# A change to a kernel

A Trainium2 kernel in Tile. Each change is traced through the code before it is run; then its result is given, and at the end why.

## The inputs

From the reference program:

~~~python
D_MODEL = 1024
BATCH = 1
SEQ = 512
DEPTH = 1
HG_HEADS = 8
HG_DK = 128
HG_DV = D_MODEL // HG_HEADS
HG_CHUNK = 32
NSA_HEADS = 8
NSA_GROUPS = 2
NSA_REP = NSA_HEADS // NSA_GROUPS
NSA_DK = 128
NSA_DV = 128
CMP_BLOCK = 32
CMP_STRIDE = 16
CMP_HIDDEN = 128
SLC_BLOCK = 64
SLC_TOPK = 16
WINDOW = 512
Q_BLOCK = 64
FORCE_SCORE = 1e4
REL_BUCKETS = 32
REL_MAX_DIST = 128
N_GROUPS = 4
EXP_PER_GROUP = 8
N_EXPERTS = N_GROUPS * EXP_PER_GROUP
TOPK_IN_GROUP = 2
D_EXPERT = D_MODEL // 2
MOE_BLOCK = 128
ALPHA = (2 * DEPTH) ** 0.25
BETA = (8 * DEPTH) ** -0.25
SPLITS = (HG_HEADS * HG_DK, HG_HEADS * HG_DK, HG_HEADS * HG_DV, HG_HEADS * HG_DV,
          NSA_HEADS * NSA_DK,
          NSA_GROUPS * NSA_DK, NSA_GROUPS * NSA_DV,
          NSA_GROUPS * NSA_DK, NSA_GROUPS * NSA_DV,
          NSA_GROUPS * NSA_DK, NSA_GROUPS * NSA_DV,
          3 * NSA_HEADS, D_MODEL, D_MODEL)
D_IN = sum(SPLITS)
kernel_name = 'hybrid_hgrn2_nsa_hmoe_block'
~~~

The reference program's inputs, by name, type and shape:

~~~text
x: float32 [1, 512, 1024]
c: float32 [1, 1024]
ada_w: float32 [1, 1024, 6144]
ada_b: float32 [1, 6144]
w_in: float32 [1, 1024, 8728]
b_in: float32 [1, 8728]
hg_lb_logits: float32 [2, 1024]
hg_norm_w: float32 [1, 1024]
cmp_pos_k: float32 [1, 32, 128]
cmp_w1_k: float32 [1, 4096, 128]
cmp_b1_k: float32 [1, 128]
cmp_w2_k: float32 [1, 128, 128]
cmp_pos_v: float32 [1, 32, 128]
cmp_w1_v: float32 [1, 4096, 128]
cmp_b1_v: float32 [1, 128]
cmp_w2_v: float32 [1, 128, 128]
rel_bias: float32 [8, 32]
w_br_hg: float32 [1, 1024, 1024]
w_br_nsa: float32 [1, 1024, 1024]
w_out: float32 [1, 1024, 1024]
ln1_g: float32 [1, 1024]
ln1_b: float32 [1, 1024]
router_grp_w: float32 [1, 1024, 4]
router_grp_b: float32 [1, 4]
router_exp_w: float32 [1, 1024, 32]
router_exp_b: float32 [1, 32]
exp_w1: float32 [1, 32, 1024, 512]
exp_w3: float32 [1, 32, 1024, 512]
exp_w2: float32 [1, 32, 512, 1024]
ln2_g: float32 [1, 1024]
ln2_b: float32 [1, 1024]
~~~

## The kernel

This version passes the check below. Parts that the changes do not touch are left out, as marked.

~~~python
import math
from contextlib import ExitStack
import numpy as np
import concourse.bass as bass
import concourse.tile as tile
from concourse import mybir
from concourse.bass import ds
from concourse._compat import with_exitstack
import concourse._compat as _compat
def _warn_once_fixed(msg, *args, **kwargs):
    pass
_compat.warn_once_per_call_stack = _warn_once_fixed
_compat.log.warn_once_per_call_stack = _warn_once_fixed
try:
    import concourse.bass as _b
    _b.log.warn_once_per_call_stack = _warn_once_fixed
except Exception:
    pass
F32 = mybir.dt.float32
F32R = mybir.dt.float32r
BF = mybir.dt.bfloat16
I32 = mybir.dt.int32
U32 = mybir.dt.uint32
AF = mybir.ActivationFunctionType
OP = mybir.AluOpType
AX = mybir.AxisListType
T, D = 512, 1024
NT = T // 128
KT = D // 128
HQ, HF, HI, HG, NQ = 0, 1024, 2048, 3072, 4096
KC, VC, KS, VS, KW, VW, NG, MGH, MGN = 5120, 5376, 5632, 5888, 6144, 6400, 6656, 6680, 7704
D_IN = 8728
NEG = -1e30
ALPHA = 2 ** 0.25
NE, FE = 32, 512
NOV = 20
SCALE = 128 ** -0.5
C_ID, C_TRI, C_IOTA, C_VAL, C_N = 0, 128, 256, 512, 513
# ... lines 39 to 55 left out
LOADS = [4, 4, 4, 4]
LN_D1, LN_D2 = 9000, 4500
MOD_F = 2
MOD_G = 2
SMALL = (8, 9)
PS_B = [0, 0]
SPREAD = [1, 1, 1, 13]
GK = 5
ORDER = [7, 0, 8, 1, 9, 2, 3, 10, 4, 5, 6]
ATT_D0, ATT_D1, ATT_D3 = 2500, [4500, 5000, 6500, 8000], 1300
CLOSE = [(0, "VV"), (2, "AVP"), (3, "AVP"), (1, "VV"), (4, "AVP"), (6, "AVP"), (5, "VV"), (7, "VV")]
class Weave:
    def __init__(self, cap=2):
        self.clk = 0.0
        self.cap = cap
        self.active = []
        self.pending = []
        self.done = set()
    def spawn(self, name, gen):
        self.pending.append((name, gen))
    def background(self, name, gen):
        self.active.append([self.clk, name, gen])
        self.cap += 1
    def fill(self):
        while len(self.active) < self.cap and self.pending:
            name, gen = self.pending.pop(0)
            self.active.append([self.clk, name, gen])
    def step(self, s):
        try:
            d = next(s[2])
            s[0] = self.clk + (d or 0.0)
        except StopIteration:
            self.active.remove(s)
            self.done.add(s[1])
            if s[1] == "late":
                self.cap -= 1
    def poll(self):
        while True:
            self.fill()
            ready = [s for s in self.active if s[0] <= self.clk]
            if not ready:
                return
            self.step(ready[0])
    def upto(self, name, there):
        while not there() and name not in self.done:
            while all(s[1] != name for s in self.active):
                name_, gen = self.pending.pop(0)
                self.active.append([self.clk, name_, gen])
            s = next(s for s in self.active if s[1] == name)
            self.clk = max(self.clk, s[0])
            self.step(s)
    def drain(self, names=None):
        while True:
            self.fill()
            left = {s[1] for s in self.active} | {n for n, _ in self.pending}
            if not left or (names is not None and not left & set(names)):
                return
            s = min(self.active, key=lambda x: x[0])
            self.clk = max(self.clk, s[0])
            self.step(s)
@with_exitstack
def hybrid_kernel(ctx, tc, a, out, dbg=None, stop=None):
    nc = tc.nc
    dbg = dbg or {}
    def probe(name, ap):
        if name in dbg:
            nc.gpsimd.dma_start(dbg[name], ap)
    ctx.enter_context(tc.manual_schedule())
    cp = ctx.enter_context(tc.tile_pool(name="cp", bufs=1))
    big = ctx.enter_context(tc.tile_pool(name="big", bufs=1))
    pp = ctx.enter_context(tc.tile_pool(name="pp", bufs=1, space=bass.MemoryType.PSUM))
    dr = ctx.enter_context(tc.tile_pool(name="dr", bufs=1, space=bass.MemoryType.DRAM))
    W = Weave()
    def Q(name, dt=F32):
        return big.tile([128, 1024], dt, name=name, tag="Q", bufs=36)
    def S(name, dt=F32):
        return big.tile([128, 512], dt, name=name, tag="S", bufs=24)
    def PS(name):
        return pp.tile([128, 512], F32, name=name, tag="ps", bufs=8)
    def small(name, w, dt=F32, bufs=2, tag=None):
        return cp.tile([128, w], dt, name=name, tag=tag or name, bufs=bufs)
    V, A, P_, PE = nc.vector, nc.scalar, nc.gpsimd, nc.tensor
    def mm(o, l, r, start, stop, pos=None):
        n = 1
        for st, c in r.ap[1:]:
            n *= c
        if r.dtype == F32:
            W.clk += max(110, 1.67 * n) if pos is None else max(54, 0.5 * n)
        elif r.dtype == F32R and n < 256:
            W.clk += 213
        else:
            W.clk += max(40, 0.42 * n)
        if pos is None:
            PE.matmul(o, l, r, start=start, stop=stop)
        else:
            PE.matmul(o, l, r, start=start, stop=stop, tile_position=pos)
    def tr(o, i, idn):
        W.clk += 107
        PE.transpose(o, i, idn)
# ... lines 155 to 161 left out
    cst = cp.tile([128, C_N], F32, name="cst")
# ... lines 163 to 180 left out
    ones = cp.tile([128, 128], F32, name="ones")
    V.memset(ones, 1.0)
    eps = cp.tile([128, 2], F32, name="eps")
# ... lines 184 to 198 left out
    def sigmoid(dst, src, nbias):
        A.activation(dst, src, AF.Exp, bias=nbias, scale=-1.0)
        A.activation(dst, dst, AF.Ln, bias=1.0)
        A.activation(dst, dst, AF.Exp, scale=-1.0)
# ... lines 203 to 207 left out
        def __init__(self, view, c0, n=256, kt=KT, raw=False, early=False):
            self.view, self.c0, self.n, self.kt, self.raw, self.early = view, c0, n, kt, raw, early
            self.kp = {128: 8, 256: 4, 280: 2}[n]
            self.np = kt // self.kp
            self.w, self.h, self.l = [], [], []
        def fetch1(self):
            kp, n, j = self.kp, self.n, len(self.w)
            w = Q("wst")[:, :kp * n].rearrange("p (k n) -> p k n", k=kp)
            nc.sync.dma_start(w, self.view[:, j * kp:(j + 1) * kp, self.c0:self.c0 + n])
            self.w.append(w)
        def fetch(self):
            while len(self.w) < self.np:
                self.fetch1()
        def split1(self, sub=None):
            kp, n, j = self.kp, self.n, len(self.h)
            wh = Q("wh", F32R)[:, :kp * n].rearrange("p (k n) -> p k n", k=kp)
            wl = Q("wl", F32R)[:, :kp * n].rearrange("p (k n) -> p k n", k=kp)
            if self.early:
                P_.tensor_mul(self.w[j], self.w[j], g1b[:, None, self.c0:self.c0 + n].to_broadcast([128, kp, n]))
            A.activation(wh, self.w[j], AF.Copy)
            (sub or V).tensor_sub(wl, self.w[j], wh.bitcast(F32))
            self.h.append(wh)
            self.l.append(wl)
        def split(self):
            while len(self.h) < self.np and not self.raw:
                self.split1()
        def H(self, k, c, m):
            return self.h[k // self.kp][:, k % self.kp, c:c + m]
        def L(self, k, c, m):
            return self.l[k // self.kp][:, k % self.kp, c:c + m]
    def three_k(ps, lh, ll, rh, rl, k, kt=KT):
        for j, (l, r) in enumerate(((lh, rh), (lh, rl), (ll, rh))):
            mm(ps, l(k), r(k), start=k == 0 and j == 0, stop=k == kt - 1 and j == 2)
    def proj_T(b, c, ps, sh=None, sl=None, ks=range(KT)):
        for k in ks:
            three_k(ps, lambda k: b.H(k, c, 128), lambda k: b.L(k, c, 128), sh or hh, sl or hl, k)
            if k % 2 == 1:
                yield
    def proj_tok(b, ps, i, sh=None, sl=None, n=None):
        sh, sl, n = sh or hh, sl or hl, n or b.n
        for k in range(KT):
            three_k(ps, lambda k: sh(k)[:, i * 128:(i + 1) * 128], lambda k: sl(k)[:, i * 128:(i + 1) * 128],
                    lambda k: b.H(k, 0, n), lambda k: b.L(k, 0, n), k)
            if k % 4 == 3:
                yield
    g1b = None
    def halves(name):
        q = [Q(name, F32R).rearrange("p (k t) -> p k t", k=2) for _ in range(4)]
        return lambda k: q[k // 2][:, k % 2, :]
# ... lines 257 to 275 left out
        for i, (b, body, pre) in enumerate(jobs):
# ... lines 277 to 291 left out
    def ada_fetch(c):
        t = []
        for s in range(2):
            u = []
            for j in range(2):
                w = Q("adaw").rearrange("p (k n) -> p k n", k=4)
                nc.sync.dma_start(w, ada[:, 4 * j:4 * j + 4, s * 1024 + c * 256:s * 1024 + (c + 1) * 256])
                u.append(w)
            t.append(u)
        adw.append(t)
# ... lines 302 to 314 left out
    cT = cp.tile([128, KT], F32, name="cT")
    ce = small("ce", KT, bufs=1)
    modb = cp.tile([128, 2, 8], F32, name="modb")
    def c_silu():
        sigmoid(ce, prow[:, 16:24], 0.0)
        V.tensor_mul(cT, ce, prow[:, 16:24])
        V.tensor_copy(modb[:, 0, :], prow[:, 0:8])
        V.tensor_scalar(modb[:, 1, :], prow[:, 8:16], 1.0, None, op0=OP.add)
    xT = [Q("xT").rearrange("p (k t) -> p k t", k=2) for _ in range(4)]
    stats = {}
    def x_norm(i):
        mv, rs = stats[i]
        V.scalar_tensor_tensor(rs[:, 1:2], mv[:, 0:1], -1.0, rs[:, 0:1], op0=OP.mult, op1=OP.mult)
        A.activation(xt[i], xt[i], AF.Identity, bias=rs[:, 1:2], scale=rs[:, 0:1])
    def x_transposed(i):
        for k4 in range(2):
            pt = PS("pxT")
            for k in range(4):
                tr(pt[:, k * 128:(k + 1) * 128], xt[i][:, (4 * k4 + k) * 128:(4 * k4 + k + 1) * 128], ident)
            src = pt.rearrange("p (k t) -> p k t", k=4)
            V.tensor_copy(xT[2 * k4][:, :, i * 128:(i + 1) * 128], src[:, 0:2])
            A.activation(xT[2 * k4 + 1][:, :, i * 128:(i + 1) * 128], src[:, 2:4], AF.Copy)
# ... lines 337 to 346 left out
    colT = cp.tile([128, 94], F32, name="colT")
    V.tensor_copy(colT, prow2[:, :94])
    b1k, b1v = colT[:, 92:93], colT[:, 93:94]
    ncolT = cp.tile([128, 68], F32, name="ncolT")
    V.tensor_scalar(ncolT, colT[:, :68], -1.0, None, op0=OP.mult)
    def bcol(off):
        j = off // 128 if off < 6656 else 52 + (off - MGH) // 128
        return colT[:, j:j + 1]
    def nbcol(off):
        j = off // 128 if off < 6656 else 52 + (off - MGH) // 128
        return ncolT[:, j:j + 1]
    hh = halves("hh")
    hl = halves("hl")
    modc = cp.tile([128, 2, 8], F32, name="modc")
# ... lines 361 to 366 left out
    def modulation(c):
        for k in range(4):
            for s in range(2):
                for j in range(2):
                    r = 64 * s + 32 * j
                    mm(pg[r:r + 32, 0:256], cT[:, 4 * j + k:4 * j + k + 1].to_broadcast([128, 32]), adw[c][s][j][:, k, :],
                       k == 0, k == 3, pos=(0, r))
        V.tensor_copy(mrow, pg[:, 0:256])
# ... lines 375 to 406 left out
    lb = cp.tile([128, 8], F32, name="lb")
    omlb = cp.tile([128, 8], F32, name="omlb")
    nomlb = cp.tile([128, 8], F32, name="nomlb")
# ... lines 410 to 420 left out
    mod_d = dr.tile([1, 4096], F32, name="mod_d")
# ... lines 422 to 446 left out
    ext_d = dr.tile([8, 640], F32, name="ext_d")
    ext2_d = dr.tile([8, 128, 640], F32, name="ext2_d")
# ... lines 449 to 457 left out
        def bkc(c, n, rows):
            j, o = divmod(c, 512)
            return bk[j][0:rows, o:o + n]
# ... lines 461 to 472 left out
    kcmp = cp.tile([128, 2, 32], F32, name="kcmp")
    V.memset(kcmp[:, :, 31:32], 0.0)
    vcmp = cp.tile([96, 2, 128], F32R, name="vcmp")
# ... lines 476 to 531 left out
    def key_out(ps, col, g, b):
        t = S("kf")
        V.tensor_scalar(t, ps, bcol(col + g * 128), None, op0=OP.add)
        s_ = slice(b * 512, (b + 1) * 512)
        o = g * 256 + b * 128
        A.activation(kTh[g][:, s_], t, AF.Copy)
        V.tensor_sub(kTl[g][:, s_], t, kTh[g][:, s_].bitcast(F32))
        A.activation(k0h[:, o:o + 128], kTh[g][:, b * 512:b * 512 + 128].bitcast(F32), AF.Copy)
        V.tensor_copy(k0l[:, o:o + 128], kTl[g][:, b * 512:b * 512 + 128].bitcast(F32))
# ... lines 541 to 545 left out
    def kw_job(b):
        for g in range(2):
            ps = PS("pk2")
            yield from proj_T(b, g * 128, ps)
            key_out(ps, KW, g, 1)
    vh = [Q("vth", F32R).rearrange("p (i d) -> p i d", i=NT) for _ in range(2)]
    vl = [Q("vtl", F32R).rearrange("p (i d) -> p i d", i=NT) for _ in range(2)]
    gts = cp.tile([128, NT, 24], F32, name="gts")
    def row_bias(col, n, name="hib"):
        bb = small(name, 280, bufs=1)
        P_.dma_start(bb[:, :n], a["b_in"][0:1, col:col + n].to_broadcast([128, n]))
        return bb
    def vs_job(col, q):
        def body(b):
            bb = row_bias(col, b.n)
            for i in range(NT):
                ps = PS("pvs")[:, :b.n]
                yield from proj_tok(b, ps, i)
                t = S("vf")
                V.tensor_add(t[:, :b.n], ps, bb[:, :b.n])
                A.activation(vh[q][:, i, :], t[:, 0:256], AF.Copy)
                V.tensor_sub(vl[q][:, i, :], t[:, 0:256], vh[q][:, i, :].bitcast(F32))
                if b.n > 256:
                    sigmoid(gts[:, i, :], t[:, 256:280], 0.0)
# ... lines 570 to 597 left out
    on = [Q("on").rearrange("p (k t) -> p k t", k=2) for _ in range(4)]
# ... lines 599 to 691 left out
    def hi_job(p):
        def body(b):
            bb = row_bias(HI + p * 256, 256)
            q = Q("v").rearrange("p (i d) -> p i d", i=NT)
            vpair[p] = q
            for i in range(NT):
                ps = PS("pv")[:, 0:256]
                yield from proj_tok(b, ps, i)
                V.tensor_add(q[:, i, :], ps, bb[:, 0:256])
        return body
    def sig_job(p, off, store):
        def body(b):
            for j in range(2):
                h = 2 * p + j
                ps = PS("psg")
                yield from proj_T(b, j * 128, ps)
                t = S("sg")
                sigmoid(t, ps, nbcol(off + h * 128))
                store[h] = t
                if off == HF:
                    hgrn_gates(h)
        return body
    def q_job(p):
        def body(b):
            for j in range(2):
                h = 2 * p + j
                ps = PS("pq")
                yield from proj_T(b, j * 128, ps)
                t = S("qin")
                V.scalar_tensor_tensor(t, ps, bcol(HQ + h * 128), gates[h][0], op0=OP.add, op1=OP.mult)
                pqs[h] = t
                W.spawn(f"hg{p}", hgrn(h))
        return body
    def c4(t):
        return t.rearrange("p (i c j) -> p i c j", i=NT, c=4)
    def bc32(f):
        return f.rearrange("p i c -> p (i c)").rearrange("p (n o) -> p n o", o=1).to_broadcast([128, 16, 32])
    def c16(t):
        return t.rearrange("p (n j) -> p n j", j=32)
# ... lines 731 to 825 left out
    ohh = lambda k: oh_[k // 2][0][:, k % 2, :]
    ohl = lambda k: oh_[k // 2][1][:, k % 2, :]
    onq = {}
    onh = lambda k: onq[k // 2][0][:, k % 2, :]
    onl = lambda k: onq[k // 2][1][:, k % 2, :]
    def on_split(hp):
        th, tl = Q("onh", F32R).rearrange("p (k t) -> p k t", k=2), Q("onl", F32R).rearrange("p (k t) -> p k t", k=2)
        A.activation(th, on[hp], AF.Copy)
        V.tensor_sub(tl, on[hp], th.bitcast(F32))
        onq[hp] = (th, tl)
        for j in range(2):
            probe(f"on{2 * hp + j}", on[hp][:, j, :])
        return
        yield
    def row_bc(name, ap):
        r = Q(name)
        P_.dma_start(r, ap.to_broadcast([128, 1024]))
        return r
    sm2 = cp.tile([128, 2, 8], F32, name="sm2")
    br = cp.tile([128, 36], F32, name="br")
    sel36 = cp.tile([128, 36], F32, name="sel36")
    V.tensor_add(sel36, ident[:, 0:36], ident[:, 64:100])
    l1g = l1b = wr = bfs = None
    def prep():
# ... lines 850 to 864 left out
        V.scalar_tensor_tensor(g1b, g1b, 1.0, gb, op0=OP.add, op1=OP.add)
# ... lines 866 to 869 left out
        V.tensor_tensor(wsv, wr, sm2[:, 0, :].rearrange("p (k o) -> p k o", o=1).to_broadcast([128, 8, 36]), op=OP.mult)
        V.tensor_reduce(wsh[:, 288:324].rearrange("p (n o) -> p n o", o=1), wsv.rearrange("p k n -> p n k"), axis=AX.X, op=OP.add)
        V.tensor_tensor(wr, wr, sm2[:, 1, :].rearrange("p (k o) -> p k o", o=1).to_broadcast([128, 8, 36]), op=OP.mult)
        V.memset(pk0[:, 288:320], 0.0)
        wr = pk0
        bfs = pk0[:, 320:512].bitcast(BF)
        V.memset(bfs[:, 0:128], 1.0)
        V.tensor_sub(bfs[:, 128:256], tri, ident)
# ... lines 878 to 884 left out
    for h in range(2):
        jobs.append((Block(wview, NQ + h * 128, 128), nq_job(h), ["bias"] if h == 0 else ["ck", "cv"]))
    def pair_jobs(p):
        return [(Block(wview, HI + p * 256), hi_job(p), None),
                (Block(wview, HF + p * 256), sig_job(p, HF, sigs), None),
                (Block(wview, HG + p * 256), sig_job(p, HG, sgs), None),
                (Block(wview, HQ + p * 256), q_job(p), None)]
    def spawn_job(f):
        def body(b):
            f()
            yield
        return (None, body, None)
    hj = [j for p in range(4) for j in pair_jobs(p)]
    for hp in range(4):
# ... lines 899 to 901 left out
        jobs += hj[n:n + SPREAD[hp]]
    jobs.insert(5, spawn_job(lambda: W.background("late", late_mod())))
    sgm = {}
    def gate_job(off, ft0):
        def body(b):
            for j in range(2):
                ps = PS("pmg")
                yield from proj_T(b, j * 128, ps)
                t = S("sgm")
                sigmoid(t, ps, nbcol(off + (ft0 + j) * 128))
                sgm[off, ft0 + j] = t
        return body
    mt = {}
    def br_job(off, ft0):
        def body(b):
            for j in range(2):
                ft = ft0 + j
                ps = PS("pbr")
                yield from proj_T(b, j * 128, ps, *((ohh, ohl) if off == MGH else (onh, onl)))
                t = sgm[off, ft]
                V.tensor_mul(t, t, ps)
                if off == MGH:
                    mt[ft] = t
                else:
                    V.tensor_add(t, t, mt[ft])
                    th, tl = S("mh", F32R), S("ml", F32R)
# ... lines 928 to 932 left out
    for off in (MGN, MGH):
        jobs += [(Block(wview, off + ft * 128), gate_job(off, ft), None) for ft in range(0, 8, 2)]
    jobs.append((None, spawn_job(lambda: W.spawn("prep", prep()))[1], ["late"]))
    jobs += [(Block(vbh, ft * 128), br_job(MGH, ft), ["hg0", "hg1", "hg2", "hg3"]) for ft in range(0, 8, 2)]
    jobs += [(None, lambda b, hp=hp: on_split(hp), [f"at{hp}"]) for hp in range(4)]
    jobs += [(Block(vbn, ft * 128), br_job(MGN, ft), ["prep"] if ft == 4 else None) for ft in range(0, 8, 2)]
    wo = [Block(vwo, c * 256, early=True) for c in range(4)]
    mh = lambda k: mt[k][0]
    ml = lambda k: mt[k][1]
    zs, l1st = {}, {}
    def x_rows(i):
        zs[i] = Q("z")
        l1st[i] = small("l1st", 24)
        A.dma_start(zs[i], x2[i * 128:(i + 1) * 128, :])
    def out_piece(b, i, q, width):
        z, o = zs[i], q * 256 % width
        if o == 0:
            out_ps[i] = PS("pyo")[:, 0:width]
        py = out_ps[i]
        yield from proj_tok(b, py[:, o:o + 256], i, mh, ml)
        if o + 256 == width:
            s_ = slice(q * 256 + 256 - width, q * 256 + 256)
            j = q * 256 // width
            V.scalar_tensor_tensor(z[:, s_], z[:, s_], ALPHA, py, op0=OP.mult, op1=OP.add)
            V.bn_stats(l1st[i][:, 6 * j:6 * j + 6], z[:, s_])
    out_ps = {}
    jobs.append((None, spawn_job(lambda: x_rows(0))[1], None))
    jobs += [(wo[q], lambda b, q=q: out_piece(b, 0, q, 512), None) for q in range(4)]
    run_jobs(jobs)
    W.drain()
# ... lines 963 to 973 left out
    gi = cp.tile([128, NT, 8], U32, name="gi")
    ei = cp.tile([128, NT, 8], U32, name="ei")
# ... lines 976 to 979 left out
    ef = cp.tile([128, 2, NT], F32, name="ef")
    pos = cp.tile([128, 2, NT], F32, name="pos")
    acc, xhh, xhl = [], [], []
    prk = PS("prk")
    lk = cp.tile([128, 7, 2, NT], F32, name="lk")
    capt, bst, far, ob, oslots, slots, slots0 = (lk[:, j] for j in range(7))
    hots0 = [S("pm", F32R).rearrange("p (i s) -> p i s", i=2) for _ in range(2)]
    pgx0, stage = [], {i: 0 for i in range(NT)}
    def gather_first(tiles, ks=range(8)):
        if not pgx0:
            pgx0.extend(PS("pgx").rearrange("p (k s) -> p k s", k=2) for _ in range(4))
        for k in ks:
            for i in tiles:
                for j, x in enumerate((xhh, xhl)):
                    mm(pgx0[k // 2][:, k % 2, :], x[i][:, k * 128:(k + 1) * 128], hots0[i // 2][:, i % 2, :],
                       i == 0 and j == 0 and k % 2 == 0, i == NT - 1 and j == 1 and k % 2 == 1)
    def ln(i, z, st):
        last = i == NT - 1
        mv, rs = layer_stats(z, "l1", st, later=True)
        V.scalar_tensor_tensor(z, z, mv[:, 0:1], l1g, op0=OP.subtract, op1=OP.mult)
        st = small("l2st", 12)
        for half in range(2):
            s_ = slice(half * 512, (half + 1) * 512)
            V.scalar_tensor_tensor(z[:, s_], z[:, s_], rs[:, 0:1], l1b[:, s_], op0=OP.mult, op1=OP.add)
            V.bn_stats(st[:, half * 6:(half + 1) * 6], z[:, s_])
        mv, rs = layer_stats(z, "l2", st, later=last)
        xh = Q("xh")
        xv, zv = xh.rearrange("p (k q) -> p q k", k=8), z.rearrange("p (q k) -> p q k", k=8)
        if last:
            for k4 in (0, 4):
                V.tensor_scalar(xv[:, :, k4:k4 + 4], zv[:, :, k4:k4 + 4], mv[:, 0:1], rs[:, 0:1], op0=OP.subtract, op1=OP.mult)
        else:
            A.activation(xv, zv, AF.Identity, bias=rs[:, 1:2], scale=rs[:, 0:1])
        probe(f"x1{i}", z)
# ... lines 1014 to 1017 left out
        for k4 in range(2):
# ... lines 1019 to 1022 left out
            t = S("h2T")
            if last and k4:
                V.tensor_copy(t, pt)
            else:
                A.activation(t, pt, AF.Copy)
            h2.append(t)
# ... lines 1029 to 1032 left out
        xhl.append(tl)
        ac = Q("acc")
        A.activation(ac, z, AF.Copy, scale=ALPHA)
        acc.append(ac)
        stage[i] = 2
        yield 700
# ... lines 1039 to 1071 left out
        V.tensor_tensor(t2, oh2[:, :, i, :], o[:, None, :].to_broadcast([128, 2, 32]), op=OP.mult)
        V.tensor_reduce(pos[:, :, i:i + 1], t2, axis=AX.X, op=OP.add)
        f_, s0 = far[:, :, i], slots0[:, :, i]
        V.tensor_scalar(f_, pos[:, :, i], 64.0, 1e5, op0=OP.is_ge, op1=OP.mult)
# ... lines 1076 to 1080 left out
    def expert_rows(name, e):
        if isinstance(e, int):
            return a[name][0, e].rearrange("(p k) n -> p (k n)", p=128)
        return a[name][0][ds(e, 1)].rearrange("e (p k) n -> p (e k n)", p=128)
    def load_unit(es, lo=0, hi=12, res=None, quarters=False):
        res = res or {n: [[] for _ in es] for n in ("exp_w1", "exp_w3", "exp_w2")}
        for t in range(lo, hi):
            name = ("exp_w1", "exp_w3", "exp_w2")[t // 4]
            for x, e in enumerate(es):
                j = t % 4
                src = expert_rows(name, e)
                if t in SMALL and isinstance(e, int) and e < 2:
                    w = [S("eh") for _ in range(2)]
                    for h in range(2):
                        nc.sync.dma_start(w[h], src[:, j * 1024 + h * 512:j * 1024 + (h + 1) * 512])
                    res[name][x].append(w)
                    continue
                w = Q("ew")
                if quarters and t >= 8:
                    nc.sync.dma_start(w.rearrange("p (k n) -> p k n", k=4),
                                      src.rearrange("p (k n) -> p k n", k=4)[:, :, j * 256:(j + 1) * 256])
                else:
                    nc.sync.dma_start(w, src[:, j * 1024:(j + 1) * 1024])
                res[name][x].append(w)
        return res
    w_first = load_unit((0, 1), 0, LOADS[0])
    for i in range(NT):
        if i:
            load_unit((0, 1), LOADS[i - 1], LOADS[i], w_first)
        width = 512 if i + 1 < NT else 256
        if i + 1 < NT:
            x_rows(i + 1)
# ... lines 1113 to 1120 left out
    for q in range(2):
        P_.dma_start(g2b[q], mod_d[0:1, 3072 + q * 512:3584 + q * 512].to_broadcast([128, 512]))
        P_.dma_start(g2t[q], a["ada_b"][0:1, 5120 + q * 512:5632 + q * 512].to_broadcast([128, 512]))
    W.upto("ln2", lambda: stage[2] >= 2)
    W.upto("ln3", lambda: stage[3] >= 1)
    W.upto("ln2", lambda: stage[2] >= 2.5)
    W.drain(["ln0", "ln1"])
    gather_first([0, 1])
    W.upto("ln2", lambda: stage[2] >= 3)
    W.upto("ln3", lambda: stage[3] >= 2)
    for q in range(2):
        P_.tensor_tensor(g2b[q], g2b[q], g2t[q], op=OP.add)
        P_.tensor_scalar(g2b[q], g2b[q], 1.0, None, op0=OP.add)
    W.drain(["ln2"])
    W.upto("ln3", lambda: stage[3] >= 3)
    gather_first([2], range(GK))
    W.drain()
    gather_first([2], range(GK, 8))
    load_unit((0, 1), 8, 12, w_first)
    gather_first([3])
    xe = [S("xe").rearrange("p (k s) -> p k s", k=2) for _ in range(4)]
    for k in range(8):
        o, s_ = xe[k // 2][:, k % 2, :], pgx0[k // 2][:, k % 2, :]
        if k // 2 % 2:
            V.tensor_scalar(o, s_, sm2[:, 1, k:k + 1], sm2[:, 0, k:k + 1], op0=OP.mult, op1=OP.add)
        else:
            A.activation(o, s_, AF.Identity, bias=sm2[:, 0, k:k + 1], scale=sm2[:, 1, k:k + 1])
    cw = cp.tile([128, 2, NT], F32, name="cw")
# ... lines 1149 to 1153 left out
    def rel_to(src, off):
        rel = small("rel", 8, bufs=4).rearrange("p (c i) -> p c i", c=2)
        V.tensor_scalar(rel, src, off, None, op0=OP.subtract)
        return rel
    def one_hots(rels):
        pm_ = [S("pm", F32R).rearrange("p (i s) -> p i s", i=2) for _ in range(2)]
        for i in range(NT):
            for j, rel in enumerate(rels):
                o = pm_[i // 2][:, i % 2, j * 128:(j + 1) * 128]
                te = small("te", 128)
                V.tensor_scalar(te, iota[:, 0:128], rel[:, 0, i:i + 1], None, op0=OP.is_equal)
                V.scalar_tensor_tensor(o, iota[:, 0:128], rel[:, 1, i:i + 1], te, op0=OP.is_equal, op1=OP.add)
        return pm_, len(rels)
    def gather(ph_):
        pm_, u = ph_
        xe = []
        for k in range(8):
            if k % 2 == 0:
                xe.append(S("xe").rearrange("p (k s) -> p k s", k=2))
            pgx = PS("pgx")[:, 0:128 * u]
            for i in range(NT):
                for j, x in enumerate((xhh, xhl)):
                    mm(pgx, x[i][:, k * 128:(k + 1) * 128], pm_[i // 2][:, i % 2, 0:128 * u], i == 0 and j == 0,
                       i == NT - 1 and j == 1)
            A.activation(xe[k // 2][:, k % 2, 0:128 * u], pgx, AF.Identity, bias=sm2[:, 0, k:k + 1], scale=sm2[:, 1, k:k + 1])
        return xe
    V.tensor_reduce(gs, eg, axis=AX.X, op=OP.add)
    V.tensor_scalar(den, dd, 1.0, None, op0=OP.add)
    V.tensor_mul(den, den, gs)
    V.reciprocal(den, den)
    V.tensor_copy(cw[:, 0, :], den[:, :, 0])
    V.tensor_mul(cw[:, 1, :], den[:, :, 0], dd[:, :, 0])
    probe("cw", cw)
    rels = {-2: rel_to(slots0, 0.0), -1: rel_to(slots0, 128.0)}
    ovf = cp.tile([128, 64], F32, name="ovf")
    ovi = cp.tile([128, 64], I32, name="ovi")
    def sort_experts():
        pcnt = PS("pcnt")
        for j in range(NT):
            mm(pcnt[:, 0:32], onesb, mb[:, j, :], j == 0, j == NT - 1)
        srt = S("srt")
        key, rk, base, cap_, t6, cnt = (srt[:, 32 * j:32 * j + 32] for j in range(6))
        V.tensor_copy(cnt, pcnt[:, 0:32])
        V.scalar_tensor_tensor(key, cnt, 32.0, iota[:, 0:32], op0=OP.mult, op1=OP.subtract)
        V.tensor_scalar(key[:, 0:4], iota[:, 0:4], -1.0, -100.0, op0=OP.mult, op1=OP.add)
        big2 = S("cmpm").bitcast(BF).rearrange("p (e f) -> p e f", e=32)
        V.tensor_tensor(big2, key[:, None, :].to_broadcast([128, 32, 32]),
                        key.rearrange("p (e o) -> p e o", o=1).to_broadcast([128, 32, 32]), op=OP.is_gt)
        V.tensor_reduce(rk.rearrange("p (e o) -> p e o", o=1), big2, axis=AX.X, op=OP.add)
        V.tensor_tensor(big2, rk[:, None, :].to_broadcast([128, 32, 32]),
                        iota[:, 0:32].rearrange("p (e o) -> p e o", o=1).to_broadcast([128, 32, 32]), op=OP.is_equal)
        V.tensor_tensor(big2, big2, iota[:, None, 0:32].to_broadcast([128, 32, 32]), op=OP.mult)
        V.tensor_reduce(ovf[:, 0:32].rearrange("p (j o) -> p j o", o=1), big2, axis=AX.X, op=OP.add)
        V.tensor_copy(ovi[:, 0:32], ovf[:, 0:32])
        t1 = S("t1")[:, :256].rearrange("p (c i e) -> p c i e", c=2, i=NT)
        def look(dst, table):
            V.tensor_tensor(t1, oh2, table[:, None, None, :].to_broadcast([128, 2, NT, 32]), op=OP.mult)
            V.tensor_reduce(dst.rearrange("p c (i o) -> p c i o", o=1), t1, axis=AX.X, op=OP.add)
        V.tensor_scalar(cap_, rk, 2.0, 64.0, op0=OP.is_lt, op1=OP.mult)
        V.tensor_scalar(t6, rk, 12.0, 32.0, op0=OP.is_lt, op1=OP.mult)
        V.tensor_add(cap_, cap_, t6)
        V.tensor_scalar(t6, rk, 28.0, 32.0, op0=OP.is_ge, op1=OP.mult)
        V.scalar_tensor_tensor(cap_, cap_, 32.0, t6, op0=OP.add, op1=OP.add)
        V.tensor_scalar(base, rk, 64.0, 128.0, op0=OP.mult, op1=OP.add)
        V.scalar_tensor_tensor(base, rk, 128.0, base, op0=OP.mult, op1=OP.min)
        V.tensor_scalar(t6, rk, 32.0, 512.0, op0=OP.mult, op1=OP.add)
        V.tensor_tensor(base, base, t6, op=OP.min)
        look(bst, base)
        look(capt, cap_)
        V.tensor_tensor(far, pos, capt, op=OP.is_ge)
        V.tensor_add(slots, bst, pos)
        V.scalar_tensor_tensor(slots, far, 1e5, slots, op0=OP.mult, op1=OP.add)
        probe("slots", slots)
        ov = S("ov")
        need, incl, st0, t5 = ov[:, 0:32], ov[:, 32:64], ov[:, 64:96], ov[:, 96:128]
        V.tensor_sub(t5, cnt, cap_)
        V.tensor_scalar(need, t5, 0.0, None, op0=OP.is_gt)
        for j in range(1, 4):
            V.scalar_tensor_tensor(need, t5, 128.0 * j, need, op0=OP.is_gt, op1=OP.add)
        V.tensor_tensor_scan(incl, need, need, 0.0, OP.add, OP.max)
        V.tensor_sub(st0, incl, need)
        look(ob, st0)
        V.scalar_tensor_tensor(oslots, ob, 128.0, pos, op0=OP.mult, op1=OP.add)
        V.tensor_sub(oslots, oslots, capt)
        V.tensor_scalar(far, far, 1e5, -1e5, op0=OP.mult, op1=OP.add)
        V.tensor_add(oslots, oslots, far)
        le = S("le").bitcast(BF)[:, 0:NOV * 32].rearrange("p (j e) -> p j e", j=NOV)
        V.tensor_tensor(le, incl[:, None, :].to_broadcast([128, NOV, 32]),
                        iota[:, 0:NOV].rearrange("p (j o) -> p j o", o=1).to_broadcast([128, NOV, 32]), op=OP.is_le)
        V.tensor_copy(ovf[:, 32:33], incl[:, 31:32])
        V.tensor_reduce(ovf[:, 33:33 + NOV].rearrange("p (j o) -> p j o", o=1), le, axis=AX.X, op=OP.add)
        V.tensor_copy(ovi[:, 32:33 + NOV], ovf[:, 32:33 + NOV])
    def weighted(rel):
        pw = S("pw").rearrange("p (i s) -> p i s", i=NT)
        tw = S("tw").rearrange("p (i s) -> p i s", i=NT)
        for i in range(NT):
            V.tensor_scalar(pw[:, i, :], iota[:, 0:128], rel[:, 0, i:i + 1], cw[:, 0, i:i + 1], op0=OP.is_equal, op1=OP.mult)
            V.tensor_scalar(tw[:, i, :], iota[:, 0:128], rel[:, 1, i:i + 1], cw[:, 1, i:i + 1], op0=OP.is_equal, op1=OP.mult)
        V.tensor_add(pw, pw, tw)
        return pw
    def unit_mm(ps, lhs, n0, ws, rhs, nk):
        m = 128 // len(ws)
        for k in range(nk):
            for x in range(len(ws)):
                mm(ps[m * x:m * x + m, :], lhs(k)[:, n0 + m * x:n0 + m * x + m], rhs(ws[x], k), k == 0, k == nk - 1,
                   pos=(0, m * x) if m < 128 else None)
    def k1(w, k):
        t = w[k // 2]
        return t[k % 2] if isinstance(t, list) else t[:, (k % 2) * 512:(k % 2 + 1) * 512]
    def up(xe, n0, ws, rhs=k1):
        lhs = lambda k: xe[k // 2][:, k % 2, :]
        p1 = PS("p1")
        unit_mm(p1, lhs, n0, ws["exp_w1"], rhs, 8)
        s1 = S("s1")
        A.activation(s1, p1, AF.Silu)
        p3 = PS("p3")
        unit_mm(p3, lhs, n0, ws["exp_w3"], rhs, 8)
        V.tensor_mul(s1, s1, p3)
        return s1
    def down_lhs(act, pw):
        at_ = PS("pat")
        for ft in range(4):
            tr(at_[:, ft * 128:(ft + 1) * 128], act.rearrange("p (q f) -> p f q", f=4)[:, ft, :], ident)
        aT = S("aT").rearrange("p (f s) -> p f s", f=4)
        A.activation(aT, at_.rearrange("p (f s) -> p f s", f=4), AF.Copy)
        ptw = PS("ptw")
        for i in range(NT):
            tr(ptw[:, i * 128:(i + 1) * 128], pw[:, i, :], ident)
        cs_ = small("cs", 1)
        pT = S("pT", F32R)
        A.activation(act, ptw, AF.Copy, accum_out=cs_)
        V.tensor_scalar(pT, ptw, 0.0, None, op0=OP.not_equal)
        return aT, pT, cs_
    def weighted_halves(py, cs_, c0, n):
        y = S("y")[:, 0:n]
        V.scalar_tensor_tensor(y, py, cs_, g2b[c0 // 512][:, c0 % 512:c0 % 512 + n], op0=OP.mult, op1=OP.mult)
        yh, yl = S("yh", F32R)[:, 0:n], S("yl", F32R)[:, 0:n]
        A.activation(yh, y, AF.Copy)
        V.tensor_sub(yl, y, yh.bitcast(F32))
        return yh, yl
    def down(act, ws, pw, rhs=k1):
        aT, pT, cs_ = down_lhs(act, pw)
        pys = [PS("py") for _ in range(2)]
        m = 128 // len(ws["exp_w2"])
        for k in range(4):
            for half in range(2):
                for x, w in enumerate(ws["exp_w2"]):
                    mm(pys[half][m * x:m * x + m, :], aT[:, k, m * x:m * x + m], rhs(w, 2 * k + half), k == 0, k == 3,
                       pos=(0, m * x) if m < 128 else None)
        ys = [weighted_halves(pys[half], cs_, half * 512, 512) for half in range(2)]
        return pT, ys
    def combine(pT, ys):
        for i in range(NT):
            for half in range(2):
                yh, yl = ys[half]
                pc_ = PS("pcb")
                mm(pc_, pT[:, i * 128:(i + 1) * 128], yh, True, False)
                mm(pc_, pT[:, i * 128:(i + 1) * 128], yl, False, True)
                s_ = slice(half * 512, (half + 1) * 512)
                V.tensor_add(acc[i][:, s_], acc[i][:, s_], pc_)
    def ev(r):
        return nc.sync.value_load(ovi[0:1, r:r + 1], min_val=0, max_val=NE - 1)
    def overflow():
        ocnt = cp.tile([128, 1], F32, name="ocnt")
        V.memset(ocnt, 0.0)
        nonlocal S
        S, s_ring = (lambda name, dt=F32: Q(name, dt)[:, 0:512]), S
        with tc.For_i(0, nblk, 1) as jb:
            ex = nc.sync.value_load(ovi[0:1, ds(jb + 33, 1)], min_val=0, max_val=NE - 1)
            rel = rel_to(oslots, ocnt)
            V.tensor_scalar(ocnt, ocnt, 128.0, None, op0=OP.add)
            pw = weighted(rel)
            xe = gather(one_hots([rel]))
            ow = [S("ow") for _ in range(2)]
            def stream(name):
                def get(k):
                    w = ow[k % 2]
                    nc.sync.dma_start(w, expert_rows(name, ex)[:, k * 512:(k + 1) * 512])
                    return w
                return get
            act = up(xe, 0, {n: [stream(n)] for n in ("exp_w1", "exp_w3")}, lambda w, k: w(k))
            combine(*down(act, {"exp_w2": [stream("exp_w2")]}, pw, lambda w, h: w(h)))
            for i in range(NT):
                V.tensor_reduce(sums[:, i, 0:3], acc[i][:, 0:768].rearrange("p (q n) -> p q n", q=3), axis=AX.X, op=OP.add)
                squares(i, 0)
        S = s_ring
    units = [-2, -1] + ORDER
    todo, hots, nblk = None, None, None
    ws = w_first
    for n, u in enumerate(units):
        pw = weighted(rels.pop(u))
        nxt = units[n + 1:n + 3] if n % 2 == 1 else []
        if nxt:
            for x in nxt:
                rels[x] = rel_to(slots, 128.0 * x)
            hots = one_hots([rels[x] for x in nxt])
        if n == 4:
            nblk = nc.values_load_multi_w_load_instructions(
                ovi[0:1, 32:33], min_val=0, max_val=NOV - 1,
                skip_runtime_bounds_check_because="a sum of fewer blocks than NOV")[1][0]
        act = up(xe, (n % 2) * 128, ws)
        if n == 0:
            sort_experts()
        w_now = ws
        if n + 1 < len(units):
            v_ = units[n + 1]
            if v_ < 0:
                es = (2, 3)
            elif v_ < 2:
                es = (ev(v_),)
            elif v_ < 7:
                es = (ev(2 * v_ - 2), ev(2 * v_ - 1))
            else:
                es = tuple(ev(4 * v_ - 16 + x) for x in range(4))
            ws = load_unit(es, quarters=n + 2 == len(units))
        if todo is not None and n + 1 < len(units):
            combine(*todo)
        if nxt:
            xe = gather(hots)
        if n + 1 < len(units):
            todo = down(act, w_now, pw)
    l2g = row_bc("l2g", a["ln2_g"])
    l2b = row_bc("l2b", a["ln2_b"])
    aT, pT, cs_ = down_lhs(act, pw)
    l3 = cp.tile([128, NT, 6], F32, name="l3")
    sums = cp.tile([128, NT, 4], F32, name="sums")
    sqs = cp.tile([128, NT, 2], F32, name="sqs")
    sq = S("sq")
    nsh = cp.tile([128, NT], F32, name="nsh")
    def squares(i, half):
        A.activation(sq, acc[i][:, half * 512:(half + 1) * 512], AF.Square, bias=nsh[:, i:i + 1],
                     accum_out=sqs[:, i, half:half + 1])
    def quarter_up(q):
        py = PS("py")[:, 0:256]
        m = 128 // len(w_now["exp_w2"])
        for k in range(4):
            for x, w in enumerate(w_now["exp_w2"]):
                mm(py[m * x:m * x + m, :], aT[:, k, m * x:m * x + m], w[q][:, k * 256:(k + 1) * 256], k == 0, k == 3,
                   pos=(0, m * x) if m < 128 else None)
        return py
    def quarter_add(q, y, i):
        o = q % 2 * 256
        terms = [(todo[0], t[:, o:o + 256]) for t in todo[1][q // 2]] + [(pT, t) for t in y]
        pc_ = PS("pcb")[:, 0:256]
        for j, (p_, t) in enumerate(terms):
            mm(pc_, p_[:, i * 128:(i + 1) * 128], t, j == 0, j == 3)
        z = acc[i][:, q * 256:(q + 1) * 256]
        V.tensor_tensor_reduce(out=z, in0=z, in1=pc_, scale=1.0, scalar=0.0, op0=OP.add, op1=OP.add,
                               accum_out=sums[:, i, q:q + 1])
    def norm_scales(t2):
        V.scalar_tensor_tensor(l3[:, t2, 1], sqs[:, t2, 1], 1.0 / D, l3[:, t2, 5], op0=OP.mult, op1=OP.add)
        A.activation(l3[:, t2, 2], l3[:, t2, 1], AF.Ln, bias=eps[:, 0:1])
        A.activation(l3[:, t2, 2], l3[:, t2, 2], AF.Exp, scale=-0.5)
        V.scalar_tensor_tensor(l3[:, t2, 3], l3[:, t2, 0], -1.0, l3[:, t2, 2], op0=OP.mult, op1=OP.mult)
    def close(i, half, how):
        s_ = slice(half * 512, (half + 1) * 512)
        z = acc[i][:, s_]
        if how == "VV":
            V.scalar_tensor_tensor(z, z, l3[:, i, 0:1], l2g[:, s_], op0=OP.subtract, op1=OP.mult)
            V.scalar_tensor_tensor(z, z, l3[:, i, 2:3], l2b[:, s_], op0=OP.mult, op1=OP.add)
        else:
            A.activation(z, z, AF.Identity, bias=l3[:, i, 3:4], scale=l3[:, i, 2:3])
            (V if how[1] == "V" else P_).tensor_mul(z, z, l2g[:, s_])
            (V if how[2] == "V" else P_).tensor_add(z, z, l2b[:, s_])
        nc.sync.dma_start(out[0, i * 128:(i + 1) * 128, s_], z)
    def quarter_y(q, py):
        return weighted_halves(py, cs_, q * 256, 256)
    py = quarter_up(0)
    y = quarter_y(0, py)
    py = quarter_up(1)
    for q in range(3):
        if q == 2:
            squares(0, 0)
            squares(1, 0)
        y, y_ = quarter_y(q + 1, py), y
        for i in range(NT):
            quarter_add(q, y_, i)
        if q < 2:
            py = quarter_up(q + 2)
        if q == 0:
            V.tensor_scalar(nsh, sums[:, :, 0], -1.0 / 256, None, op0=OP.mult)
    squares(2, 0)
    squares(3, 0)
    overflow()
    A.preload_act_table_set("natural_log_exp_and_others")
    V.tensor_reduce(l3[:, :, 4:5], sums[:, :, 0:3], axis=AX.X, op=OP.add)
    for i in range(NT):
        quarter_add(3, y, i)
    V.tensor_add(l3[:, :, 0], sums[:, :, 3], l3[:, :, 4])
    V.scalar_tensor_tensor(l3[:, :, 2], l3[:, :, 0], 1.0 / D, nsh, op0=OP.mult, op1=OP.add)
    V.tensor_mul(l3[:, :, 2], l3[:, :, 2], l3[:, :, 2])
    V.scalar_tensor_tensor(l3[:, :, 5], sqs[:, :, 0], 1.0 / D, l3[:, :, 2], op0=OP.mult, op1=OP.subtract)
    V.tensor_scalar(l3[:, :, 0], l3[:, :, 0], 1.0 / D, None, op0=OP.mult)
    for i in (0, 1):
        squares(i, 1)
    norm_scales(slice(0, 2))
    for i in (2, 3):
        squares(i, 1)
    for j, (piece, how) in enumerate(CLOSE):
        if j == 1:
            norm_scales(slice(2, 4))
        close(piece // 2, piece % 2, how)
_INS = ['x', 'c', 'ada_w', 'ada_b', 'w_in', 'b_in', 'hg_lb_logits', 'hg_norm_w',
# ... lines 1457 to 1460 left out
def kernel(**inputs):
# ... lines 1462 to 1468 left out
    for name, x in [(n, inputs[n]) for n in _INS] + list(const_arrays().items()):
        x = _np.ascontiguousarray(x)
        arrays[f"in_{name}_dram"] = x
        args[name] = nc.dram_tensor(f"in_{name}_dram", x.shape, _mybir.dt.from_np(x.dtype), kind="ExternalInput").ap()
    out = nc.dram_tensor("out_0_dram", (1, T, D), F32, kind="ExternalOutput").ap()
# ... lines 1474 to 1478 left out
~~~

## The check

Each version is built for the chip and then run in the instruction-level simulator with its race detector on. The run must end, and the outputs must be finite and agree with the reference within bounds. A version can fail by a data race, a semaphore race, a deadlock, NaN or inf, wrong values, a read of memory that it has not written, or a refusal by the build. The simulator fills memory that was never written with NaN and refuses most reads of bytes that still belong to an earlier tile. Tile gives a tile its slot at its first write; tiles of one tag take their slots in the order in which the code first writes them, while other ready work may be reordered; a deadlock over slots is found when the kernel is built.

## Change 1, to the kernel above

~~~diff
--- before.py
+++ after.py
@@ -1192,11 +1192,12 @@
         for j in range(NT):
             mm(pcnt[:, 0:32], onesb, mb[:, j, :], j == 0, j == NT - 1)
         srt = S("srt")
-        key, rk, base, cap_, t6, cnt = (srt[:, 32 * j:32 * j + 32] for j in range(6))
+        key, rk, base, cap_, t6, cnt, need, incl, st0, t5 = (srt[:, 32 * j:32 * j + 32] for j in range(10))
         V.tensor_copy(cnt, pcnt[:, 0:32])
         V.scalar_tensor_tensor(key, cnt, 32.0, iota[:, 0:32], op0=OP.mult, op1=OP.subtract)
         V.tensor_scalar(key[:, 0:4], iota[:, 0:4], -1.0, -100.0, op0=OP.mult, op1=OP.add)
-        big2 = S("cmpm").bitcast(BF).rearrange("p (e f) -> p e f", e=32)
+        cmpm = S("cmpm").bitcast(BF)
+        big2 = cmpm.rearrange("p (e f) -> p e f", e=32)
         V.tensor_tensor(big2, key[:, None, :].to_broadcast([128, 32, 32]),
                         key.rearrange("p (e o) -> p e o", o=1).to_broadcast([128, 32, 32]), op=OP.is_gt)
         V.tensor_reduce(rk.rearrange("p (e o) -> p e o", o=1), big2, axis=AX.X, op=OP.add)
@@ -1224,8 +1225,6 @@
         V.tensor_add(slots, bst, pos)
         V.scalar_tensor_tensor(slots, far, 1e5, slots, op0=OP.mult, op1=OP.add)
         probe("slots", slots)
-        ov = S("ov")
-        need, incl, st0, t5 = ov[:, 0:32], ov[:, 32:64], ov[:, 64:96], ov[:, 96:128]
         V.tensor_sub(t5, cnt, cap_)
         V.tensor_scalar(need, t5, 0.0, None, op0=OP.is_gt)
         for j in range(1, 4):
@@ -1237,7 +1236,7 @@
         V.tensor_sub(oslots, oslots, capt)
         V.tensor_scalar(far, far, 1e5, -1e5, op0=OP.mult, op1=OP.add)
         V.tensor_add(oslots, oslots, far)
-        le = S("le").bitcast(BF)[:, 0:NOV * 32].rearrange("p (j e) -> p j e", j=NOV)
+        le = cmpm[:, 0:NOV * 32].rearrange("p (j e) -> p j e", j=NOV)
         V.tensor_tensor(le, incl[:, None, :].to_broadcast([128, NOV, 32]),
                         iota[:, 0:NOV].rearrange("p (j o) -> p j o", o=1).to_broadcast([128, NOV, 32]), op=OP.is_le)
         V.tensor_copy(ovf[:, 32:33], incl[:, 31:32])
@@ -1260,12 +1259,14 @@
     def k1(w, k):
         t = w[k // 2]
         return t[k % 2] if isinstance(t, list) else t[:, (k % 2) * 512:(k % 2 + 1) * 512]
-    def up(xe, n0, ws, rhs=k1):
+    def up(xe, n0, ws, rhs=k1, mid=None):
         lhs = lambda k: xe[k // 2][:, k % 2, :]
         p1 = PS("p1")
         unit_mm(p1, lhs, n0, ws["exp_w1"], rhs, 8)
         s1 = S("s1")
         A.activation(s1, p1, AF.Silu)
+        if mid:
+            mid()
         p3 = PS("p3")
         unit_mm(p3, lhs, n0, ws["exp_w3"], rhs, 8)
         V.tensor_mul(s1, s1, p3)
@@ -1317,7 +1318,7 @@
         ocnt = cp.tile([128, 1], F32, name="ocnt")
         V.memset(ocnt, 0.0)
         nonlocal S
-        S, s_ring = (lambda name, dt=F32: Q(name, dt)[:, 0:512]), S
+        S, s_ring = (lambda name, dt=F32: Q(name, dt)[:, 0:512] if name in ("ow", "xe", "pm") else s_ring(name, dt)), S
         with tc.For_i(0, nblk, 1) as jb:
             ex = nc.sync.value_load(ovi[0:1, ds(jb + 33, 1)], min_val=0, max_val=NE - 1)
             rel = rel_to(oslots, ocnt)
@@ -1333,14 +1334,13 @@
                 return get
             act = up(xe, 0, {n: [stream(n)] for n in ("exp_w1", "exp_w3")}, lambda w, k: w(k))
             combine(*down(act, {"exp_w2": [stream("exp_w2")]}, pw, lambda w, h: w(h)))
-            for i in range(NT):
-                V.tensor_reduce(sums[:, i, 0:3], acc[i][:, 0:768].rearrange("p (q n) -> p q n", q=3), axis=AX.X, op=OP.add)
-                squares(i, 0)
         S = s_ring
     units = [-2, -1] + ORDER
     todo, hots, nblk = None, None, None
     ws = w_first
+    sort_experts()
     for n, u in enumerate(units):
+        last = n + 1 == len(units)
         pw = weighted(rels.pop(u))
         nxt = units[n + 1:n + 3] if n % 2 == 1 else []
         if nxt:
@@ -1351,9 +1351,7 @@
             nblk = nc.values_load_multi_w_load_instructions(
                 ovi[0:1, 32:33], min_val=0, max_val=NOV - 1,
                 skip_runtime_bounds_check_because="a sum of fewer blocks than NOV")[1][0]
-        act = up(xe, (n % 2) * 128, ws)
-        if n == 0:
-            sort_experts()
+        act = up(xe, (n % 2) * 128, ws, mid=(lambda: combine(*todo)) if last else None)
         w_now = ws
         if n + 1 < len(units):
             v_ = units[n + 1]
@@ -1366,12 +1364,13 @@
             else:
                 es = tuple(ev(4 * v_ - 16 + x) for x in range(4))
             ws = load_unit(es, quarters=n + 2 == len(units))
-        if todo is not None and n + 1 < len(units):
+        if todo is not None and not last:
             combine(*todo)
         if nxt:
             xe = gather(hots)
-        if n + 1 < len(units):
+        if not last:
             todo = down(act, w_now, pw)
+    overflow()
     l2g = row_bc("l2g", a["ln2_g"])
     l2b = row_bc("l2b", a["ln2_b"])
     aT, pT, cs_ = down_lhs(act, pw)
@@ -1392,11 +1391,9 @@
                    pos=(0, m * x) if m < 128 else None)
         return py
     def quarter_add(q, y, i):
-        o = q % 2 * 256
-        terms = [(todo[0], t[:, o:o + 256]) for t in todo[1][q // 2]] + [(pT, t) for t in y]
         pc_ = PS("pcb")[:, 0:256]
-        for j, (p_, t) in enumerate(terms):
-            mm(pc_, p_[:, i * 128:(i + 1) * 128], t, j == 0, j == 3)
+        for j, t in enumerate(y):
+            mm(pc_, pT[:, i * 128:(i + 1) * 128], t, j == 0, j == 1)
         z = acc[i][:, q * 256:(q + 1) * 256]
         V.tensor_tensor_reduce(out=z, in0=z, in1=pc_, scale=1.0, scalar=0.0, op0=OP.add, op1=OP.add,
                                accum_out=sums[:, i, q:q + 1])
@@ -1434,7 +1431,6 @@
             V.tensor_scalar(nsh, sums[:, :, 0], -1.0 / 256, None, op0=OP.mult)
     squares(2, 0)
     squares(3, 0)
-    overflow()
     A.preload_act_table_set("natural_log_exp_and_others")
     V.tensor_reduce(l3[:, :, 4:5], sums[:, :, 0:3], axis=AX.X, op=OP.add)
     for i in range(NT):
~~~

### Trace

1. The hunks in order.
- `sort_experts`: tiles `ov` and `le` (tag S) disappear. Ten 32-wide slices now share `srt`, and `le` becomes a view of `cmpm`.
- `up`: takes a callback `mid`, called between the `Silu` and `p3`; it touches tag "ps".
- `overflow`: only "ow", "xe" and "pm" go to tag Q; other tiles go to tag S through `s_ring`. The recomputation of `sums` and squares goes.
- Unit loop: `sort_experts()` moves ahead of unit 0. The last `up` runs `combine(*todo)`. `overflow()` moves from after the third quarter to just after the loop.
- `quarter_add`: four matmuls become two, and `todo` leaves.

2. Do the slices in `srt` fit and stay apart? `range(10)` against ten names: key, rk, base, cap_, t6, cnt, need, incl, st0, t5. The last is 288:320 of 512 columns. `t5 = cnt - cap_` reads columns 160:192 and 96:128. After `cnt` is written by `tensor_copy(cnt, pcnt[:, 0:32])` nothing rewrites it, and `cap_` ends with `scalar_tensor_tensor(cap_, cap_, 32.0, t6...)`. `need` is written by `is_gt` over all 32 columns before the loop over j reads it; `incl` by the scan before `st0`; `st0` before `look(ob, st0)`. Every read has its writer, and each operand starts at partition 0, so the Trainium skill's different-quadrant hazard for two SBUF inputs does not arise.

3. Does `le` destroy a live `big2`? `cmpm` is 512 fp32, hence 1024 bf16 columns; `le` takes 20 × 32 = 640. The last reader of `big2` is the `tensor_reduce` into `ovf[:, 0:32]`, many Vector instructions earlier, and both are views of one tile, so Tile orders the overwrite. `le` is written in full before the reduction into `ovf[:, 33:53]`.

4. Does the early `sort_experts()` read anything too soon? It needs `mb`, `oh2`, `pos`, `iota` and `onesb`. `W.drain()` has finished the `ln` generators, which write `pos`; `mb` and `oh2` are made in omitted lines, in or before that work, since the first-unit one-hots already depend on them. It writes `slots`, `capt`, `bst`, `far`, `ob` and `oslots`. Would that disturb the first two units? `rels = {-2: rel_to(slots0, 0.0), -1: rel_to(slots0, 128.0)}` reads `slots0`, the seventh slice of `lk`, and stands before the call. Nothing is disturbed.

5. Slots at that place: S has 24. Printed live tiles are `xe` 4, the `eh` halves (t = 8, 9; two experts; two halves: 8) and probably `g2b` 2, whose allocation is omitted. Then `srt`, `cmpm`, `t1` make 17. Earlier the sort came with unit 0's `pw` and `s1` also held and used five tiles, so pressure falls. `pcnt` takes one PSUM slot after the `pgx0` readers have been issued; those readers free their banks without needing `pcnt`.

6. Trace of `todo`. There are 2 + 11 = 13 units, n = 0..12. At n = 0 `todo` is None, and the end sets it to unit 0's `down`. At n = 1 combine adds unit 0. At n = 11 combine adds unit 10, then `todo = down` of unit 11. At n = 12 `last` is true, `mid` adds unit 11 during `up`, and the ordinary combine is skipped by `not last`. Each unit is added once. The lambda reads `todo` when called, and it still holds unit 11 then.

7. Can `mid` lock PSUM? `p1` is filled, `A.activation(s1, p1, AF.Silu)` is issued before `mid()`, and combine then asks for eight `pcb` slots in turn, each freed by its own `tensor_add`. `p3` comes after. None of these readers waits on `p3`, so slots keep coming back. For S: `xe` 4, `pw`, `tw`, `s1`, `todo` 5 and `g2b` 2, about 14 of 24.

8. Is the new `S` lambda sound? Inside it `s_ring` is a local of `overflow`, bound by the same tuple assignment before any call; `S` is nonlocal, so `weighted`, `gather`, `up` and `down` see it. "pm" and "xe" become 512-column slices of Q, with the same rearranged shapes as before. `S = s_ring` restores it.

9. Now `overflow()` stands where the last unit's `w2` is still unread. How many Q slots does that hold? The last entry of `ORDER` is 6, which takes `v_ < 7` and two experts, so `exp_w2` is 2 × 4 = 8 tiles. With `acc` 4 and up to 8 for `xhh`/`xhl` that is 20 of 36. The body needs `pm` 2, `xe` 4, `ow` 2: 8 at most, 28 in all. `l2g` and `l2b` are now written afterwards. Would four experts have mattered? 28 + 8 = 36 would still fit by this count.

10. S inside the loop: held from outside are `act`, `pw` and `g2b` 2. A trip uses `pw`, `tw`, `s1`, `aT`, `pT`, and `y`, `yh`, `yl` for two halves: 11. That is 15 of 24, and every body tile has its last reader in the same trip. The names `act`, `pw`, `xe` and `rel` are locals of `overflow`, so the outer `act` and `pw` survive for `down_lhs(act, pw)`. `cs` has two slots; the outer one is now taken after the loop.

11. Loop prerequisites: `nblk` is loaded at n = 4, after the sort wrote `ovi[:, 32:53]`. `oslots` was written in the sort; `ocnt` is zeroed before the loop. With zero trips `acc` is unchanged. With one trip `rel` subtracts 0 and `ocnt` becomes 128; later trips add 128 each, against `ob * 128`.

12. Are the sums right without the recomputation? `sums` and `squares` are created after the call now, and the body no longer names them, so no unbound name is met. When `quarter_add(0, y, i)` runs, `acc` holds units 0 to 11 and all overflow blocks; it adds unit 12 and writes `sums` for the finished quarter. `squares(i, 0)` at q = 2 reads quarters 0 and 1, both finished. Nothing changes those quarters afterwards, so the removed refresh is unnecessary.

13. `quarter_add` flags: `y` is `(yh, yl)`, so j = 0 starts and j = 1 stops. The Trainium skill's PSUM rule, that the first matmul of a group clears the bits, holds, and the bank belongs to one `pcb` tile. Width 256 matches `y` from `quarter_y`.

14. Does the tail keep its table? The body's `Silu` runs before `down_lhs`; `preload_act_table_set` still follows `squares(3, 0)` and precedes `norm_scales`. Copy and Square between them get whatever load the build places.

15. Weighing: no step ends in a failure. The riskiest new access is the reading of the last unit's `exp_w2`, `act` and `pw` after a dynamic loop that takes slots of the same tags. It closes by the slot counts and by `if name in ("ow", "xe", "pm") else s_ring(name, dt)`, which spreads the body over both rings. Residual doubt lies in omitted Q and S holders and in how the builder carries held tiles across the loop. The forecast is that the version passes.

Verdict before the run: it passes the check (chance of passing: 86 in 100).

### Result

The version passed the check. It also gave the right result on a Trainium2 chip.

## Why change 1 passed

A near version deadlocked:

~~~text
DeadlockException: Deadlock detected!
Tile pw_10814 (needed by I-10790, BassTileLoopBlock from kernel.py::1322) is waiting for a slot of tag 'Q' of pool 'big' (bufs=36); only 20 of that tag's slots are held (by acc_6756, acc_6935, acc_7118, acc_7244, ew_10530, ew_10532, ew_10534, ew_10536, ew_10538, ew_10540, ew_10542, ew_10544, xhh_6752, xhh_6931, xhh_7114, xhh_7240, xhl_6753, xhl_6932, xhl_7115, xhl_7241), but this control-flow block can't start until as many are free as its body uses.
If the tiles on a line above must be live at the same time, raise bufs= for their tag or give some of them another tag.
  line 1470, in kernel: with _tile.TileContext(nc) as tc:
~~~

From that version to this one:

~~~diff
--- before.py
+++ after.py
@@ -1319,5 +1319,5 @@
         V.memset(ocnt, 0.0)
         nonlocal S
-        S, s_ring = (lambda name, dt=F32: Q(name, dt)[:, 0:512]), S
+        S, s_ring = (lambda name, dt=F32: Q(name, dt)[:, 0:512] if name in ("ow", "xe", "pm") else s_ring(name, dt)), S
         with tc.For_i(0, nblk, 1) as jb:
             ex = nc.sync.value_load(ovi[0:1, ds(jb + 33, 1)], min_val=0, max_val=NE - 1)
~~~

The easiest place to break is the demand of `overflow()` on tag Q at its new position, before the last unit's `exp_w2` is read. The near version's message gives the rule: the loop block cannot start until as many slots are free as its body uses. It lists 20 held Q slots: four `acc`, four `xhh`, four `xhl`, eight `ew`. That leaves 16 of 36.

With every `S` call sent to Q, the code's body counts 19 tiles: `pw` and `tw`, two `pm`, four `xe`, two `ow`, `s1`, `aT`, `pT`, and `y`, `yh`, `yl` for two halves. The 19 is a count from the code; the message does not print it. The eight `ew` tiles are freed only by `quarter_up` after the loop, so waiting cannot help.

The line `if name in ("ow", "xe", "pm") else s_ring(name, dt)` leaves 8 on Q, so 28 of 36, and puts 11 on S, beside about four held there.

The all-Q lambda also stands in the kernel before the change, which passes. There `overflow()` follows `quarter_up(3)`, so the `ew` tiles are gone: 12 plus `l2g` and `l2b` plus 19 is 33, which fits.

The trace in hindsight. Steps 9 and 10 decided it: 20 held Q slots, 8 for the body, and 11 body tiles on S. The message confirms the 20 by name. Those steps added held tiles and the whole body together, which is the test the message states.



Step 4 rested on left-out lines for `mb` and `oh2`, and steps 5, 7 and 10 guessed that `g2b` sits on tag S. The result settles that the builder found enough slots and that the early sort had its inputs. The chip's right result covers the inputs that were run; how many overflow trips those made is not printed.

To carry over. When a dynamic loop is moved ahead of the last read of tiles in a tag, add the slots held at its start to all the slots of that tag that its body's own tiles take (here `pm`, `xe` and `ow`, not the held `acc`, `xhh` and `xhl` that it also uses), and compare with `bufs`; those slots have to be free first.
